# A change to a kernel

A Trainium2 kernel in raw Bass. Each change is traced through the code before it is run; then its result is given, and at the end why.

## The inputs

From the reference program:

~~~python
D_MODEL = 1024
BATCH = 1
SEQ = 2048
DEPTH = 2
DEC_BATCH = 1
DEC_SEQ = 64
PAST_LEN = 2048
CHUNK = 64
N_A_LAYERS = DEPTH // 2
N_B_LAYERS = DEPTH - N_A_LAYERS
D_RNN = D_MODEL
GATE_BLOCK = 256
N_GATE_BLOCKS = D_RNN // GATE_BLOCK
CONV_W = 4
LRU_C = 8.0
HEAD_DIM = 64
N_HEADS = D_MODEL // HEAD_DIM
N_KV = 2
GROUP = N_HEADS // N_KV
WINDOW = 128
WIN_CHUNKS = WINDOW // CHUNK
EPS = 1e-6
NEG = -1e30
kernel_name = "yoco_rglru_swa_sink_stream_step"
_drawn_inputs = setup_inputs
def setup_inputs(seed: int = 0) -> dict:
    key = jax.random.key(seed)
    ks = jax.random.split(key, 32)
    f32 = jnp.float32
    nrm = lambda k, shape, scale: jax.random.normal(k, shape, f32) * scale
    u = jax.random.uniform(ks[14], (N_A_LAYERS, D_RNN), f32, 0.9, 0.999)
    return {
        "x_prompt": nrm(ks[0], (BATCH, SEQ, D_MODEL), 1.0),
        "x_sample": nrm(ks[1], (DEC_BATCH, DEC_SEQ, D_MODEL), 1.0),
        "state_conv": nrm(ks[2], (N_A_LAYERS, DEC_BATCH, CONV_W - 1, D_RNN), 1.0),
        "state_rglru": nrm(ks[3], (N_A_LAYERS, DEC_BATCH, D_RNN), 0.5),
        "cache_k_win": nrm(ks[4], (DEC_BATCH, WINDOW, N_KV, HEAD_DIM), 1.0),
        "cache_v_win": nrm(ks[5], (DEC_BATCH, WINDOW, N_KV, HEAD_DIM), 1.0),
        "norm_a": 1.0 + nrm(ks[6], (N_A_LAYERS, D_MODEL), 0.02),
        "w_in_a": nrm(ks[7], (N_A_LAYERS, D_MODEL, 2 * D_RNN), D_MODEL ** -0.5),
        "conv_w": nrm(ks[8], (N_A_LAYERS, CONV_W, D_RNN), CONV_W ** -0.5),
        "conv_b": nrm(ks[9], (N_A_LAYERS, D_RNN), 0.02),
        "w_gate_x": nrm(ks[10], (N_A_LAYERS, N_GATE_BLOCKS, GATE_BLOCK, GATE_BLOCK), GATE_BLOCK ** -0.5),
        "b_gate_x": nrm(ks[11], (N_A_LAYERS, D_RNN), 0.02),
        "w_gate_a": nrm(ks[12], (N_A_LAYERS, N_GATE_BLOCKS, GATE_BLOCK, GATE_BLOCK), GATE_BLOCK ** -0.5),
        "b_gate_a": nrm(ks[13], (N_A_LAYERS, D_RNN), 0.02),
        "lru_lambda": jnp.log(u) - jnp.log1p(-u),
        "w_out_a": nrm(ks[15], (N_A_LAYERS, D_RNN, D_MODEL), D_RNN ** -0.5),
        "norm_kv": 1.0 + nrm(ks[16], (D_MODEL,), 0.02),
        "w_kv": nrm(ks[17], (D_MODEL, 2 * N_KV * HEAD_DIM), D_MODEL ** -0.5),
        "k_norm": 1.0 + nrm(ks[18], (HEAD_DIM,), 0.02),
        "norm_b": 1.0 + nrm(ks[19], (N_B_LAYERS, D_MODEL), 0.02),
        "w_in_b": nrm(ks[20], (N_B_LAYERS, D_MODEL, 2 * N_HEADS * HEAD_DIM), D_MODEL ** -0.5),
        "q_norm": 1.0 + nrm(ks[21], (N_B_LAYERS, HEAD_DIM), 0.02),
        "sinks": nrm(ks[22], (N_B_LAYERS, N_HEADS), 0.5),
        "w_out_b": nrm(ks[23], (N_B_LAYERS, N_HEADS * HEAD_DIM, D_MODEL), (N_HEADS * HEAD_DIM) ** -0.5),
    }
def setup_inputs(seed=0):
    import zlib
    import numpy as np
    out = dict(_drawn_inputs(seed))
    spreads = {}
    factors = {'b_gate_x': 7.186,
     'b_gate_a': 8.0,
     'norm_kv': 2.853,
     'k_norm': 2.835,
     'norm_b': 8.0,
     'q_norm': 8.0,
     'sinks': 8.0}
    for name, (base, spread) in spreads.items():
        noise = np.random.default_rng([zlib.crc32(name.encode()), seed]).standard_normal(out[name].shape)
        drawn = base * np.exp(spread * noise) if base else spread * noise
        out[name] = __import__('jax').numpy.asarray(drawn.astype(out[name].dtype))
    for name, factor in factors.items():
        out[name] = (out[name] * factor).astype(out[name].dtype)
    return out
~~~

## The kernel

This version passes the check below. Parts that the changes do not touch are left out, as marked.

~~~python
from contextlib import ExitStack
import concourse.bass as bass
from concourse import mybir
from concourse.alu_op_type import AluOpType as ALU
F32 = mybir.dt.float32
F32R = mybir.dt.float32r
ACT = mybir.ActivationFunctionType
AX = mybir.AxisListType
P = 128
D = 1024
NB = D // P
SAMPLE = 64
PROMPT = 2048
TOTAL = SAMPLE + PROMPT
# ... lines 15 to 20 left out
PT = 352
PN = TOTAL // PT
RT = 264
RN = TOTAL // RT
AT = 256
AN = PROMPT // AT
NG = 4
SLOTS_A, SLOTS_B, SLOTS_C = 8, 6, 2
UNITS_IN_A, UNITS_GATE, UNITS_OUT_A, UNITS_KV = 16, 4, 8, 2
U_A1 = 0
U_GATE = U_A1 + UNITS_IN_A
U_OUT_A = U_GATE + UNITS_GATE
U_KV = U_OUT_A + UNITS_OUT_A
U_B1 = U_KV + UNITS_KV
U_OUT_B = U_B1 + 16
# ... lines 36 to 50 left out
def known(s, low, high):
    return low <= s <= high if isinstance(s, int) else True
def cols(start, n):
    return bass.ds(start, n)
def build(nc, A):
    stack = ExitStack()
    with stack:
# ... lines 58 to 66 left out
        w_hi_a = sb("w_hi_a", [P, SLOTS_A, D], F32R)
        w_lo_a = sb("w_lo_a", [P, SLOTS_A, D], F32R)
# ... lines 69 to 99 left out
        phase_end = sem("phase_end")
# ... lines 101 to 103 left out
        w_hi_b = msb("w_hi_b", [P, SLOTS_B, D], F32R)
        w_lo_b = msb("w_lo_b", [P, SLOTS_B, D], F32R)
        def slot(k, extra=None):
            if k < SLOTS_A:
                return w_hi_a[:, k, :], w_lo_a[:, k, :]
            if k < SLOTS_A + SLOTS_B:
                return w_hi_b[:, k - SLOTS_A, :], w_lo_b[:, k - SLOTS_A, :]
            return extra[0][:, k - SLOTS_A - SLOTS_B, :], extra[1][:, k - SLOTS_A - SLOTS_B, :]
        def project_memory(tag, heads):
            with ExitStack() as own:
                b = tensors(own)
                m = Parts()
                m.tag, m.heads = tag, heads
                m.banks = [bank[(0 if heads else 4) + i] for i in range(4)]
                m.sum_bank = bank[4 if heads else 0]
                hi0, lo0 = b(f"{tag}_hi0", [P, NB, PT], F32R), b(f"{tag}_lo0", [P, NB, PT], F32R)
                m.x = b(f"{tag}_x", [P, 4 if heads else NB, PT])
                if heads:
                    m.sq, m.acc, m.std = b(f"{tag}_sq", [P, 1, PT]), b(f"{tag}_acc", [P, 1, PT]), b(f"{tag}_std", [P, PT])
                m.extra = (b(f"{tag}_w_hi", [P, SLOTS_C, D], F32R), b(f"{tag}_w_lo", [P, SLOTS_C, D], F32R))
                m.hi = [hi0, b(f"{tag}_hi1", [P, NB, PT], F32R)]
                m.lo = [lo0, b(f"{tag}_lo1", [P, NB, PT], F32R)]
                if heads:
                    m.q = b(f"{tag}_q", [P, 4, PT])
# ... lines 128 to 136 stand in the diff
            m.sq_added = sem(f"{tag}_sq_added")
            m.ms_done = sem(f"{tag}_ms_done")
            m.std_done = sem(f"{tag}_std_done")
            m.rstd_done = sem(f"{tag}_rstd_done")
            m.proj_done = sem(f"{tag}_proj_done")
            m.evacuated = sem(f"{tag}_evacuated")
            m.silu_done = sem(f"{tag}_silu_done")
            m.q2_done = sem(f"{tag}_q2_done")
            m.qms_done = sem(f"{tag}_qms_done")
            m.qstd_done = sem(f"{tag}_qstd_done")
            m.qrec_done = sem(f"{tag}_qrec_done")
            m.q_normed = sem(f"{tag}_q_normed")
            if not heads:
                m.halo_read, m.conv_step, m.conv_done = sem(f"{tag}_halo_read"), sem(f"{tag}_conv_step"), sem(f"{tag}_conv_done")
                m.halo_set = sem(f"{tag}_halo_set")
            m.x_loaded = sems(f"{tag}_x_loaded", m.x.shape[1])
# ... lines 153 to 159 stand in the diff
            r = Parts()
            r.xc = b("r_xc", [P, NG, 2, RT])
            r.xc_hi = b("r_xc_hi", [P, 2, 2, RT], F32R)
            r.xc_lo = b("r_xc_lo", [P, 2, 2, RT], F32R)
            r.ti = b("r_ti", [P, 2, 2, RT])
            r.tr = b("r_tr", [P, 2, 2, RT])
            r.a = b("r_a", [P, 2, 2, RT])
            r.th = b("r_th", [P, 2, 2, RT])
            r.y_hi = [b(f"r_y_hi{i}", [P, NB, RT], F32R) for i in range(2)]
            r.y_lo = [b(f"r_y_lo{i}", [P, NB, RT], F32R) for i in range(2)]
            r.k = b("r_k", [P, RT])
            r.v = b("r_v", [P, RT])
            r.std = b("r_std", [P, RT])
            r.rstd = b("r_rstd", [P, RT])
            r.acc = b("r_acc", [P, RT])
            r.k2 = b("r_k2", [P, RT])
            r.x1 = b("r_x1", [P, 2, RT])
            r.x1_hi = b("r_x1_hi", [P, 2, RT], F32R)
            r.x1_lo = b("r_x1_lo", [P, 2, RT], F32R)
            r.sq = b("r_sq", [P, 2, RT])
            r.sg = b("r_sg", [P, 2, 2, RT])
# ... lines 181 to 197 left out
        r.out_done = sem("r_out_done")
# ... lines 199 to 203 left out
        r.kv_mm = sem("r_kv_mm")
        r.ms_done = sem("r_ms_done")
# ... lines 206 to 216 left out
        b1 = project_memory("b1", True)
        b1.first_weights, b1.next_units = False, 8
        b1.source, b1.dst, b1.unit, b1.gain, b1.phase = A["x1"], (A["qn"], A["sgb"]), U_B1, G_B, 2
        mid.close()
        with ExitStack() as own:
            b = tensors(own)
# ... lines 223 to 236 left out
            b("m_gap", [P, 2 * SLOTS_B * D - used])
# ... lines 238 to 247 left out
        m.xres_loaded, m.stored = sems("m_xres_loaded", 2), sems("m_stored", 2)
# ... lines 249 to 268 left out
        m.out_done = sem("m_out_done")
# ... lines 270 to 275 left out
        def load_input(eng, m, s, blk):
# ... lines 277 to 279 left out
            eng.dma_start(m.x[:, blk % nx, :], m.source.rearrange("(b p) t -> p b t", p=P)[:, blk, cols(s * PT, PT)])\
               .then_inc(m.x_loaded[blk % nx], 16)
        def high_input(eng, m, s, par, blk):
            nx, n = m.x.shape[1], NB * s + blk
            eng.wait_ge(m.x_loaded[blk % nx], 16 * ((NB // nx) * s + blk // nx + 1))
            if blk == 0:
                need(eng, m.proj_done, 2 * NB * (s - 1))
            nc.scalar.activation(m.hi[par][:, blk, :], m.x[:, blk % nx, :], ACT.Copy,
                                 scale=vec[:, m.gain, blk:blk + 1]).then_inc(m.x_hi, 1)
            need(eng, m.sq_added, n)
            nc.scalar.activation(m.sq[:, 0, :], m.x[:, blk % nx, :], ACT.Square).then_inc(m.sq_done, 1)
        def low_input(eng, m, s, par, blk):
            nx, n = m.x.shape[1], NB * s + blk
            eng.wait_ge(m.x_hi, n + 1)
            nc.vector.scalar_tensor_tensor(out=m.lo[par][:, blk, :], in0=m.x[:, blk % nx, :],
                                           scalar=vec[:, m.gain, blk:blk + 1], in1=m.hi[par][:, blk, :].bitcast(F32),
                                           op0=ALU.mult, op1=ALU.subtract).then_inc(m.x_lo, 1)
            eng.wait_ge(m.sq_done, n + 1)
            if blk == 0:
                need(eng, m.ms_done, s)
                nc.vector.tensor_copy(m.acc[:, 0, :], m.sq[:, 0, :]).then_inc(m.sq_added, 1)
            else:
                eng.wait_ge(m.sq_added, n)
                nc.vector.tensor_tensor(m.acc[:, 0, :], m.acc[:, 0, :], m.sq[:, 0, :], ALU.add)\
                  .then_inc(m.sq_added, 1)
        def run_project(eng, m, body):
            if m.first_weights:
                body(0, 0)
            body(1, 1)
            with eng.Fori(0, (PN - 2) // 2) as i:
# ... lines 310 to 320 stand in the diff
                        t = s - 1
                        if j >= NB:
                            eng.wait_ge(m.silu_done, NB * t + j - NB + 1)
                        elif m.heads:
                            eng.wait_ge(m.q_normed, NB * t + j + 1)
                        else:
                            eng.wait_ge(m.conv_done, NB * t + j + 1)
                        dst = m.dst[j // NB].rearrange("(b p) t -> p b t", p=P)
                        eng.dma_start(dst[:, j % NB, cols(t * PT, PT)], m.out[:, place(j), :])\
                           .then_inc(m.stored[place(j)], 16)
            run_project(eng, m, body)
            for stored in m.stored:
                eng.wait_ge(stored, 16 * PN * NB // 2)
            eng.sem_inc(phase_end, 1)
        def project_scalar(eng, m, after):
            def body(s, par):
                t = s - 1
                if known(s, 1, PN):
                    eng.wait_ge(m.ms_done, t + 1)
                    need(eng, m.evacuated, 2 * NB * t)
                    nc.scalar.activation(m.std[:, :], m.sum_bank[:, 0:PT], ACT.Sqrt, scale=1.0 / D,
                                         bias=eps[:, 0:1]).then_inc(m.std_done, 1)
                for j in range(2 * NB):
                    if known(s, 1, PN):
                        if m.heads and j < NB:
# ... lines 346 to 350 left out
                    if blk is not None:
                        if m.heads and blk == 0 and isinstance(s, int) and s == 1:
                            eng.wait_ge(phase_end, 2)
                        high_input(eng, m, s, par, blk)
                    if known(s, 1, PN):
                        if m.heads and 2 <= j < NB + 2:
# ... lines 357 to 359 left out
                            nc.scalar.activation(m.qstd[:, :], bank[5 + q % 2][:, 0:PT], ACT.Sqrt,
# ... lines 361 to 365 left out
                    unit = project_unit(m, s, j)
                    if unit:
                        high_part(eng, *unit)
# ... lines 369 to 372 left out
        def decays(eng):
# ... lines 374 to 379 left out
            e, z, z2, acc, tmp = (lw[:, k, :] for k in (1, 2, 3, 4, 5))
# ... lines 381 to 384 left out
            step(nc.vector.memset(acc, 1.0 / (2 * LW_TERMS + 1)))
            for k in range(LW_TERMS - 1, -1, -1):
                step(nc.vector.tensor_tensor(acc, acc, z2, ALU.mult))
                step(nc.vector.tensor_scalar(acc, acc, 1.0 / (2 * k + 1), None, ALU.add))
            step(nc.vector.tensor_tensor(acc, acc, z, ALU.mult))
            step(nc.vector.tensor_scalar(tmp, vec[:, LAM, :], -1.0, 0.0, ALU.mult, ALU.max))
            step(nc.vector.scalar_tensor_tensor(out=tmp, in0=acc, scalar=2.0, in1=tmp, op0=ALU.mult, op1=ALU.add))
            nc.vector.tensor_scalar(neg_decay[:, :], tmp, -4.0, None, ALU.mult)
            nc.vector.tensor_scalar(decay[:, :], tmp, 4.0, None, ALU.mult).then_inc(lw_step, 1)
        def project_vector(eng, m, after):
            def norm_head(t, q):
# ... lines 396 to 398 left out
                need(eng, m.stored[place(q)], stored_before(t, q))
                nc.vector.tensor_tensor(m.out[:, place(q), :], m.q[:, q % 4, :], m.qstd[:, :], ALU.mult)\
                  .then_inc(m.q_normed, 1)
            def continue_input(s, par, j):
                blk = input_place(s, j)
                if blk is not None:
                    if m.heads and blk == 0 and isinstance(s, int) and s == 1:
                        eng.wait_ge(phase_end, 2)
                    low_input(eng, m, s, par, blk)
                unit = project_unit(m, s, j)
                if unit and unit[0] < VECTOR_UNITS:
                    low_part(eng, nc.vector, unit[0])
                after(s, j)
            def body(s, par):
                t = s - 1
                if known(s, 1, PN):
                    eng.wait_ge(m.std_done, t + 1)
                    nc.vector.reciprocal(m.std[:, :], m.std[:, :]).then_inc(m.rstd_done, 1)
                for j in range(2 * NB):
                    if known(s, 1, PN):
                        eng.wait_ge(m.rstd_done, t + 1)
                        eng.wait_ge(m.proj_done, 2 * NB * t + j + 1)
                        if m.heads and NB <= j < NB + 3:
                            norm_head(t, j - 3)
                        if j >= NB:
                            need(eng, m.stored[place(j)], stored_before(t, j))
                            dst = m.out[:, place(j), :]
                        elif m.heads:
# ... lines 427 to 431 left out
                        if m.heads and j < NB:
                            need(eng, m.q_normed, NB * t + j - 3)
                        nc.vector.tensor_tensor(dst, m.banks[j % 4][:, 0:PT], m.std[:, :], ALU.mult)\
                          .then_inc(m.evacuated, 1)
                        if m.heads and 3 <= j < NB:
                            norm_head(t, j - 3)
                    continue_input(s, par, j)
            def branch(s, t, j):
                n, q = NB * t + j, j % 2
                first = isinstance(t, int) and t == 0
                parts = ((0, 0, SAMPLE), (SAMPLE + HALO, SAMPLE, PT - SAMPLE)) if first else ((0, 0, PT),)
                need(eng, m.conv_done, n - 1)
                for w0, o, width in parts:
                    op = nc.vector.tensor_tensor(m.xb[:, q, w0 + HALO:w0 + HALO + width], m.banks[j % 4][:, o:o + width],
                                                 m.std[:, o:o + width], ALU.mult)
                op.then_inc(m.evacuated, 1)
                need(eng, m.halo_set, n - NB + 1)
# ... lines 449 to 455 left out
                need(eng, m.stored[place(j)], stored_before(t, j))
# ... lines 457 to 471 left out
                op.then_inc(m.conv_done, 1)
                if first:
                    nc.vector.tensor_copy(halo_sample[:, j, :], m.xb[:, q, SAMPLE:SAMPLE + HALO])
                    end = PT + HALO
                else:
                    end = PT
                nc.vector.tensor_copy(halo[:, j, :], m.xb[:, q, end:end + HALO]).then_inc(m.halo_set, 1)
            run_project(eng, m, body)
        def project_tensor(eng, m, after):
            def head_sum(t, q):
                eng.wait_ge(m.q2_done, NB * t + q + 1)
                need(eng, m.qstd_done, NB * t + q - 1)
                nc.tensor.matmul(bank[5 + q % 2][:, 0:PT], head_ones[:, :], m.q2[:, q % 2, :], start=True, stop=True)\
                  .then_inc(m.qms_done, 1)
            def body(s, par):
                if not known(s, 1, PN):
                    return
                t, tp = s - 1, 1 - par
                for j in range(2 * NB):
                    eng.wait_ge(w_split, m.unit + j + 1)
                    need(eng, m.evacuated, 2 * NB * t + j - 3)
                    w = slot(j, m.extra)
                    for n, (kt, (pw, px)) in enumerate((kt, q) for kt in range(NB) for q in three):
# ... lines 495 to 497 left out
                        mm = nc.tensor.matmul(m.banks[j % 4][:, 0:PT], w[pw][:, kt * P:(kt + 1) * P], x[:, kt, :],
                                              start=(n == 0), stop=(n == 3 * NB - 1))
                    mm.then_inc(m.proj_done, 1)
                    if j == 0:
                        eng.wait_ge(m.sq_added, NB * (t + 1))
                        need(eng, m.std_done, t)
                        nc.tensor.matmul(m.sum_bank[:, 0:PT], ones[:, :], m.acc[:, 0, :], start=True, stop=True)\
                          .then_inc(m.ms_done, 1)
                    after(s, j)
                    if m.heads and 2 <= j < NB + 2:
# ... lines 508 to 513 left out
        def slot_of(u):
            if u < U_GATE:
                return slot(u - U_A1, a1.extra)
            if u < U_B1:
                return slot(u - U_GATE)
            return slot(u - U_B1, b1.extra) if u < U_OUT_B else slot(u - U_OUT_B)
        def high_part(eng, u, freed=None, count=0):
            eng.wait_ge(raw_loaded[u % 2], 16 * (u // 2 + 1))
            if freed is not None:
                eng.wait_ge(freed, count)
            nc.scalar.activation(slot_of(u)[0], raw[:, u % 2, :], ACT.Copy).then_inc(w_high, 1)
        def low_part(eng, ops, u):
            high, low = slot_of(u)
            eng.wait_ge(w_high, u + 1)
            ops.tensor_tensor(low, raw[:, u % 2, :], high.bitcast(F32), ALU.subtract).then_inc(w_split, 1)
        def low_units(eng, first, end):
            for u in range(first, end):
                if u >= VECTOR_UNITS:
                    low_part(eng, nc.gpsimd, u)
                if u + 2 < UNITS:
                    load_unit(eng, u + 2)
        def place(j):
            return 2 * (j // NB) + j % 2
        def stored_before(t, j):
            return 16 * (NB // 2 * t + j % NB // 2)
        def input_place(s, j):
            blk = j if isinstance(s, int) and s == 0 else j - 3
            return blk if known(s, 0, PN - 1) and 0 <= blk < NB else None
        def project_unit(m, s, j):
            if not isinstance(s, int):
                return None
            if m.first_weights and s == 0 and j in (0, 2, 4, 6, 8):
# ... lines 546 to 570 stand in the diff
        sga_src = A["sga"].rearrange("(b p) t -> p b t", p=P)
        x_src = A["xT"].rearrange("(b p) t -> p b t", p=P)
        x1_dst = A["x1"].rearrange("(b p) t -> p b t", p=P)
        conv0 = A["conv0"].rearrange("(b p) t -> p b t", p=P)
        def back_pair(s, g):
            t, pair, lag = (s - 1, g - 2, 1) if g >= 2 else (s - 2, g + 2, 2)
            return (t, 2 * pair) if known(s, lag, RN - 1 + lag) else None
        EARLY = {(PN, 9): 0, (PN, 13): 1}
        def run_recurrent(eng, turn, last, after=None):
            def body(s, par):
                for g in range(NG):
                    if not (isinstance(s, int) and s == 0 and g < len(EARLY)):
                        turn(s, par, g)
                    if after:
                        after(s, g)
            run_steps(eng, 2, RN - 2, last, body)
        def ahead(s, par, g):
            if g < NG - 1:
                return (s, g + 1) if known(s, 0, RN - 1) else None
            return (s + 1, 0) if known(s, 0, RN - 2) else None
        def queries_inputs(s, g):
            at = {(RN, 2): (0,), (RN, 3): (1, 2), (RN + 1, 0): (3, 4), (RN + 1, 1): (5, 6, 7)}
            return at.get((s, g), ()) if isinstance(s, int) else ()
        def lagged(s, par, g, d):
            if g >= d:
                return (s, par, g - d) if known(s, 0, RN - 1) else None
            return (s - 1, 1 - par, g - d + NG) if known(s, 1, RN) else None
        def recurrent_sync(eng):
# ... lines 599 to 602 left out
            def load_gate(s, g):
                n, q = NG * s + g, g % 2
                need(eng, r.y_done, n - 1)
                eng.dma_start(r.sg[:, q, :, :], sga_src[:, 2 * g:2 * g + 2, cols(s * RT, RT)])\
                   .then_inc(r.sg_loaded[q], 16)
            def load_x(pair, q):
                t, blk = pair[0], pair[1] + q
                need(eng, r.x1_stored[q], 16 * (NB // 2 * t + blk // 2))
                need(eng, r.sq_done, NB * t + blk - 1)
                need(eng, r.x1_low, NB * t + blk - 1)
                eng.dma_start(r.x1[:, q, :], x_src[:, blk, cols(t * RT, RT)]).then_inc(r.x_loaded[q], 16)
            def store_x1(pair, q):
                t, blk = pair[0], pair[1] + q
                eng.wait_ge(r.resid_done, NB * t + blk + 1)
                eng.dma_start(x1_dst[:, blk, cols(t * RT, RT)], r.x1[:, q, :]).then_inc(r.x1_stored[q], 16)
            def body(s, par):
                for g in range(NG):
                    if isinstance(s, int) and (s, g) == (RN + 1, 3):
                        for stored in r.x1_stored:
                            eng.wait_ge(stored, 16 * RN * NB // 2)
                        eng.sem_inc(r.x1_free, 1)
                    pair = back_pair(s, g)
                    behind = back_pair(s, g + 1) if g < NG - 1 else back_pair(s + 1, 0)
                    if g < 2 and known(s, 1, RN - 1):
                        load_branch(s, g + 2)
                    if g >= 2 and known(s, 0, RN - 2):
# ... lines 629 to 635 stand in the diff
                    if pair:
                        store_x1(pair, 1)
                    if behind:
                        load_x(behind, 1)
                    if known(s, 2, RN + 1) and g == 3:
                        t = s - 2
                        eng.wait_ge(r.kv_read, 2 * (t + 1))
                        eng.dma_start(A["v"][:, cols(t * RT, RT)], r.v[:, :]).then_inc(r.v_stored, 16)
                        eng.wait_ge(r.k_done, t + 1)
                        eng.dma_start(A["k"][:, cols(t * RT, RT)], r.k[:, :]).then_inc(r.k_stored, 16)
                    if isinstance(s, int) and (s, g) == (RN, 2):
                        eng.wait_ge(r.y_low, NG * RN)
                        for stored in r.x1_stored:
                            eng.wait_ge(stored, 16 * NB)
                        for blk in range(4):
                            load_input(eng, b1, 0, blk)
                    for blk in {(RN, 3): (4,), (RN + 1, 0): (5, 6), (RN + 1, 1): (7,)}.get((s, g), ()) \
                            if isinstance(s, int) else ():
                        load_input(eng, b1, 0, blk)
            def start():
                eng.wait_ge(a1.proj_done, 2 * NB * (PN - 1))
                for stored in a1.stored[0:2]:
# ... lines 658 to 665 stand in the diff
            eng.wait_ge(r.h_kept, NG * RN)
            eng.dma_start(A["h_prompt"], h_last[:, :]).then_inc(misc_stored, 16)
            eng.dma_start(A["h_sample"], h_sample[:, :]).then_inc(misc_stored, 16)
            eng.wait_ge(misc_stored, 64)
            eng.wait_ge(r.v_stored, 16 * RN)
            eng.wait_ge(r.k_stored, 16 * RN)
            for i in range(2):
                eng.wait_ge(r.x1_stored[i], 16 * RN * NB // 2)
            eng.sem_inc(phase_end, 1)
        def recurrent_vector(eng):
            def high(s, g):
                n, q = NG * s + g, g % 2
                eng.wait_ge(r.xc_loaded[g], 16 * (s + 1))
                need(eng, r.gates_done, 4 * (n - 1))
                nc.vector.tensor_copy(r.xc_hi[:, q, :, :], r.xc[:, g, :, :]).then_inc(r.xc_high, 1)
            def one_minus(s, par, g):
                n, q = NG * s + g, g % 2
                eng.wait_ge(r.a2_done, n + 1)
                nc.vector.scalar_tensor_tensor(out=r.th[:, q, :, :], in0=r.tr[:, q, :, :], scalar=1.0,
                                               in1=r.th[:, q, :, :], op0=ALU.add, op1=ALU.mult).then_inc(r.m2_done, 1)
            def gated_input(s, par, g):
# ... lines 687 to 690 left out
            def scan(s, par, g):
                n, q = NG * s + g, g % 2
                first = isinstance(s, int) and s == 0
                eng.wait_ge(r.bx_done, n + 1)
                need(eng, r.h_kept, n - NG + 1)
                for blk in range(2):
                    c = 2 * g + blk
                    if first:
                        nc.vector.tensor_tensor_scan(r.th[:, q, blk, 0:SAMPLE], r.a[:, q, blk, 0:SAMPLE],
                                                     r.ti[:, q, blk, 0:SAMPLE], vec[:, H0, c:c + 1],
                                                     ALU.mult, ALU.add)
                        i = nc.vector.tensor_tensor_scan(r.th[:, q, blk, SAMPLE:RT], r.a[:, q, blk, SAMPLE:RT],
                                                         r.ti[:, q, blk, SAMPLE:RT], 0.0, ALU.mult, ALU.add)
                    else:
                        i = nc.vector.tensor_tensor_scan(r.th[:, q, blk, :], r.a[:, q, blk, :], r.ti[:, q, blk, :],
                                                         h_last[:, c:c + 1], ALU.mult, ALU.add)
                    i.then_inc(r.scan_done, 1)
                eng.wait_ge(r.scan_done, 2 * n + 2)
                if first:
                    nc.vector.tensor_copy(h_sample[:, 2 * g:2 * g + 2], r.th[:, q, :, SAMPLE - 1])
                nc.vector.tensor_copy(h_last[:, 2 * g:2 * g + 2], r.th[:, q, :, RT - 1]).then_inc(r.h_kept, 1)
# ... lines 712 to 719 stand in the diff
                t, blk = pair[0], pair[1] + q
                mth = NB * t + blk
                eng.wait_ge(r.out_done, mth + 1)
                eng.wait_ge(r.x_loaded[q], 16 * (NB // 2 * t + blk // 2 + 1))
                nc.vector.tensor_tensor(r.x1[:, q, :], bank[4 + q][:, 0:RT], r.x1[:, q, :], ALU.add)\
                  .then_inc(r.resid_done, 1)
                eng.wait_ge(r.resid_done, mth + 1)
                need(eng, r.kv_mm, mth - 1)
                nc.vector.tensor_scalar(r.x1_hi[:, q, :], r.x1[:, q, :], vec[:, G_KV, blk:blk + 1], None, ALU.mult)\
                  .then_inc(r.x1_high, 1)
                need(eng, r.sq_added, mth - 1)
                nc.vector.tensor_tensor(r.sq[:, q, :], r.x1[:, q, :], r.x1[:, q, :], ALU.mult).then_inc(r.sq_done, 1)
                eng.wait_ge(r.x1_high, mth + 1)
                nc.vector.scalar_tensor_tensor(out=r.x1_lo[:, q, :], in0=r.x1[:, q, :],
                                               scalar=vec[:, G_KV, blk:blk + 1], in1=r.x1_hi[:, q, :].bitcast(F32),
                                               op0=ALU.mult, op1=ALU.subtract).then_inc(r.x1_low, 1)
            def add_square(pair, q):
                t, blk = pair[0], pair[1] + q
                mth = NB * t + blk
                eng.wait_ge(r.sq_done, mth + 1)
                if blk == 0:
                    need(eng, r.ms_done, t)
                    nc.vector.tensor_copy(r.acc[:, :], r.sq[:, q, :]).then_inc(r.sq_added, 1)
                else:
                    eng.wait_ge(r.sq_added, mth)
                    nc.vector.tensor_tensor(r.acc[:, :], r.acc[:, :], r.sq[:, q, :], ALU.add).then_inc(r.sq_added, 1)
            def tail_read(t):
                eng.wait_ge(r.std_done, t + 1)
                need(eng, r.kv_read, 2 * t)
                nc.vector.reciprocal(r.rstd[:, :], r.std[:, :]).then_inc(r.rstd_done, 1)
                eng.wait_ge(r.rstd_done, t + 1)
                eng.wait_ge(r.kv_mm, NB * (t + 1))
# ... lines 752 to 758 left out
            def tail_norm(t):
                eng.wait_ge(r.kstd_done, t + 1)
                nc.vector.reciprocal(r.std[:, :], r.std[:, :]).then_inc(r.krec_done, 1)
                eng.wait_ge(r.krec_done, t + 1)
                nc.vector.scalar_tensor_tensor(out=r.k[:, :], in0=r.k[:, :], scalar=vec[:, KN, 0:1], in1=r.std[:, :],
                                               op0=ALU.mult, op1=ALU.mult).then_inc(r.k_done, 1)
            def turn(s, par, g):
# ... lines 766 to 780 left out
                if known(s, 2, RN + 1) and g == 2:
                    tail_read(s - 2)
                if known(s, 2, RN + 1) and g == 3:
# ... lines 784 to 788 left out
            def after_project(s, j):
                if isinstance(s, int) and (s, j) == (PN, NB):
                    decays(eng)
                if isinstance(s, int) and (s, j) in ((PN, 7), (PN, 12)):
                    turn(0, 0, 0 if j == 7 else 1)
            def after_slot(s, g):
                for blk in queries_inputs(s, g):
                    low_input(eng, b1, 0, 0, blk)
            project_vector(eng, a1, after_project)
            run_recurrent(eng, turn, RN + 2, after_slot)
            eng.wait_ge(r.x1_free, 1)
        def recurrent_scalar(eng):
# ... lines 801 to 825 left out
            def turn(s, par, g):
# ... lines 827 to 831 left out
                if known(s, 2, RN + 1) and g == 2:
                    eng.wait_ge(r.ms_done, t + 1)
                    need(eng, r.k_done, t)
                    nc.scalar.activation(r.std[:, :], bank[5][:, 0:RT], ACT.Sqrt, scale=1.0 / D,
                                         bias=eps[:, 0:1]).then_inc(r.std_done, 1)
                if known(s, 2, RN + 1) and g == 3:
                    eng.wait_ge(r.rstd_done, t + 1)
                    eng.wait_ge(r.kms_done, t + 1)
                    nc.scalar.activation(r.std[:, :], bank[5][:, 0:RT], ACT.Sqrt, scale=1.0 / HEAD,
                                         bias=eps[:, 0:1]).then_inc(r.kstd_done, 1)
                if known(s, 0, RN - 1):
                    gates(s, g)
                for unit in recurrent_units(s, g):
                    high_part(eng, *unit)
            def after_project(s, j):
                if isinstance(s, int) and (s, j) in EARLY:
                    turn(0, 0, EARLY[s, j])
            def after_slot(s, g):
                for blk in queries_inputs(s, g):
                    high_input(eng, b1, 0, 0, blk)
            project_scalar(eng, a1, after_project)
            run_recurrent(eng, turn, RN + 2, after_slot)
        def recurrent_gpsimd(eng):
# ... lines 855 to 866 left out
                eng.wait_ge(r.y_high, n + 1)
                nc.gpsimd.tensor_tensor(r.y_lo[par][:, 2 * g:2 * g + 2, :], r.th[:, q, :, :],
                                        r.y_hi[par][:, 2 * g:2 * g + 2, :].bitcast(F32), ALU.subtract)\
                  .then_inc(r.y_low, 1)
            def scan_input(s, par, g):
                n, q = NG * s + g, g % 2
                eng.wait_ge(r.ix_done, n + 1)
                eng.wait_ge(r.mult_done, n + 1)
                nc.gpsimd.tensor_tensor(r.ti[:, q, :, :], r.ti[:, q, :, :], r.th[:, q, :, :], ALU.mult)\
                  .then_inc(r.bx_done, 1)
            def turn(s, par, g):
                one, two = lagged(s, par, g, 1), lagged(s, par, g, 2)
                if isinstance(s, int) and (s, g) == (0, 0):
                    low(0, 0)
                if ahead(s, par, g):
                    low(*ahead(s, par, g))
                if two:
                    output(*two)
                if one:
                    scan_input(*one)
            low_units(eng, 0, U_GATE + 7)
# ... lines 888 to 895 stand in the diff
                eng.wait_ge(w_split, U_GATE + g + 1)
                eng.wait_ge(r.xc_low, n + 1)
                w, x = slot(g), (r.xc_hi, r.xc_lo)
                for mat in range(2):
                    for ob in range(2):
                        need(eng, r.gates_read, 4 * (n - 1) + 2 * mat + ob + 1)
                        for i, (kt, (pw, px)) in enumerate((kt, c) for kt in range(2) for c in three):
                            at = (mat * 2 + kt) * 2 * P + ob * P
                            mm = nc.tensor.matmul(bank[2 * mat + ob][:, 0:RT], w[pw][:, at:at + P],
                                                  x[px][:, q, kt, :], start=(i == 0), stop=(i == 5))
                        mm.then_inc(r.gates_done, 1)
            def kv(t, blk):
                mth = NB * t + blk
                eng.wait_ge(r.x1_low, mth + 1)
                if blk == 0:
                    need(eng, r.kv_read, 2 * t)
                    eng.wait_ge(w_split, U_KV + 2)
                for o in range(2):
                    w = slot(UNITS_GATE + UNITS_OUT_A + o)
                    for i, (pw, px) in enumerate(three):
                        mm = nc.tensor.matmul(bank[6 + o][:, 0:RT], w[pw][:, blk * P:(blk + 1) * P],
                                              (r.x1_hi, r.x1_lo)[px][:, blk % 2, :],
                                              start=(blk == 0 and i == 0), stop=(blk == NB - 1 and i == 2))
                mm.then_inc(r.kv_mm, 1)
            def out(t, tp, blk):
# ... lines 921 to 929 left out
                w = slot(UNITS_GATE + blk)
# ... lines 931 to 933 left out
                mm.then_inc(r.out_done, 1)
            def token_sum(t):
                eng.wait_ge(r.sq_added, NB * (t + 1))
                eng.wait_ge(r.resid_done, NB * (t + 1))
                nc.tensor.matmul(bank[5][:, 0:RT], ones[:, :], r.acc[:, :], start=True, stop=True)\
                  .then_inc(r.ms_done, 1)
# ... lines 940 to 945 left out
            def turn(s, par, g):
                pair, tail = back_pair(s, g), known(s, 2, RN + 1)
                if isinstance(s, int) and (s, g) == (0, 0):
                    eng.wait_ge(a1.std_done, PN)
                if isinstance(s, int) and (s, g) == (1, 2):
                    eng.wait_ge(a1.evacuated, 2 * NB * PN)
# ... lines 952 to 959 left out
                if tail and g == 3 and known(s, 2, RN):
                    key_sum(s - 2, False)
                if known(s, 0, RN - 1):
# ... lines 963 to 966 left out
            def after_project(s, j):
                if isinstance(s, int) and (s, j) in EARLY:
                    turn(0, 0, EARLY[s, j])
# ... lines 970 to 972 left out
            project_tensor(eng, a1, after_project)
            run_recurrent(eng, turn, RN + 2)
            eng.wait_ge(r.gates_read, 4 * NG * RN)
            project_tensor(eng, b1, after_queries)
# ... lines 977 to 995 left out
        def out_block(s, i):
            if i == 0:
                return (s - 2, 7) if known(s, 3, LAST) else None
            return (s - 1, i - 1) if known(s, 2, LAST - 1) else None
        def attention_sync(eng):
# ... lines 1001 to 1024 left out
                    eng.dma_start(m.sg[0][:, :, 0:SAMPLE], sgb_src[:, :, 0:SAMPLE]).then_inc(m.sg_loaded[0], 16)
                else:
                    eng.dma_start(m.sg[par][:, :, :], sgb_src[:, :, cols((s - 1) * AT + SAMPLE, AT)])\
                       .then_inc(m.sg_loaded[par], 16)
            def start():
                eng.wait_ge(b1.proj_done, 2 * NB * (PN - 1))
                eng.wait_ge(b1.x_lo, NB * PN)
                eng.wait_ge(b1.sq_done, NB * PN)
                for stored in b1.stored:
                    eng.wait_ge(stored, 16 * NB // 2)
                tile(0, 0)
                tile(1, 1)
            def body(s, par):
                for i in range(units(s)):
                    ob = out_block(s, i)
                    if ob:
                        load_residual(*ob)
                    if i == 1 and known(s, 1, AN - 1):
                        tile(s + 1, 1 - par)
                        tile_gate(s + 1, 1 - par)
            def load_residual(ts, blk):
                nth = NB * (ts - 1) + blk
# ... lines 1047 to 1053 stand in the diff
            run_attention(eng, body)
            load_residual(AN - 1, 7)
            for blk in range(NB):
                need(eng, m.added, NB * (AN - 1) + blk - 1)
                eng.dma_start(m.xres[:, blk % 2, 0:AT], x1_dst[:, blk, TOTAL - AT:TOTAL])\
                   .then_inc(m.xres_loaded[blk % 2], 16)
                eng.dma_start(m.xres[:, blk % 2, AT:AT + SAMPLE], x1_dst[:, blk, 0:SAMPLE])\
                   .then_inc(m.xres_loaded[blk % 2], 16)
            for q in range(2):
                eng.wait_ge(m.stored[q], 16 * (4 * (AN - 1) + 8))
            eng.wait_ge(misc_stored, 160)
        def run_attention(eng, body):
            for s in range(4):
                body(s, s % 2)
            with eng.Fori(0, (AN - 4) // 2) as i:
                body(i * 2 + 4, 0)
                body(i * 2 + 5, 1)
            body(AN, 0)
        def loaded(eng, s, par):
            eng.wait_ge(m.tile_loaded[par], s * 56 + (112 if par == 0 else 56))
        def valid(s, i):
            return WINDOW - CHUNK * (i // 2) if isinstance(s, int) and s == 1 and i < 4 else 0
        def attention_tensor(eng):
# ... lines 1077 to 1132 left out
            def output(ts, tp, blk, width):
# ... lines 1134 to 1143 left out
                mm.then_inc(m.out_done, 1)
# ... lines 1145 to 1157 left out
            eng.wait_ge(b1.evacuated, 2 * NB * PN)
# ... lines 1159 to 1166 left out
        def attention_vector(eng):
# ... lines 1168 to 1223 left out
            def add(ts, blk, width):
                nth, q = NB * (ts - 1) + blk, blk % 2
                eng.wait_ge(m.out_done, nth + 1)
                eng.wait_ge(m.xres_loaded[q], residual_count(ts, blk))
                each = 2 if isinstance(ts, int) and ts == AN else 1
                need(eng, m.stored[q], 16 * (4 * (ts - 1) + each * (blk // 2)))
                nc.vector.tensor_tensor(m.out[:, q, 0:width], out_bank(ts, blk)[:, 0:width], m.xres[:, q, 0:width], ALU.add)\
                  .then_inc(m.added, 1)
            def body(s, par):
                for i in range(units(s)):
# ... lines 1234 to 1245 left out
                    if i == units(s) - 2 and known(s, 0, AN - 1):
                        scale_keys(s + 1, 1 - par)
            def after_project(s, j):
                if isinstance(s, int) and (s, j) == (PN, 12):
# ... lines 1250 to 1252 left out
            project_vector(eng, b1, after_project)
# ... lines 1254 to 1270 left out
        def attention_scalar(eng):
            def store(ts, blk, width):
                nth = NB * (ts - 1) + blk
                eng.wait_ge(m.added, nth + 1)
                eng.dma_start(y_dst[:, blk, cols((ts - 1) * AT + SAMPLE, AT)], m.out[:, blk % 2, 0:AT])\
                   .then_inc(m.stored[blk % 2], 16)
                if width > AT:
                    eng.dma_start(y_dst[:, blk, 0:SAMPLE], m.out[:, blk % 2, AT:width]).then_inc(m.stored[blk % 2], 16)
# ... lines 1279 to 1346 left out
        def _(eng):
# ... lines 1348 to 1354 left out
            low_units(eng, U_B1, UNITS)
            attention_gpsimd(eng)
        @block.scalar
        def _(eng):
# ... lines 1359 to 1364 left out
            project_scalar(eng, b1, nothing)
# ... lines 1366 to 1396 left out
def layout(inputs):
# ... lines 1398 to 1408 left out
    def heads(v):
        return np.tile(np.tile(v, 2)[:, None], (1, NB))
    vec = np.stack([blocks(g["norm_a"][0]), blocks(g["norm_kv"]), blocks(g["norm_b"][0]), blocks(g["b_gate_x"][0]),
                    blocks(g["b_gate_a"][0]), blocks(g["lru_lambda"][0]), blocks(g["conv_b"][0]),
                    blocks(g["state_rglru"][0, 0]), heads(g["k_norm"]), heads(g["q_norm"][0])]
# ... lines 1414 to 1449 left out
~~~

## The check

Each version is built for the chip and then run in the instruction-level simulator with its race detector on. The run must end, and the outputs must be finite and agree with the reference within bounds. A version can fail by a data race, a semaphore race, a deadlock, NaN or inf, wrong values, a read of memory that it has not written, or a refusal by the build. The simulator fills memory that was never written with NaN and refuses most reads of bytes that still belong to an earlier tile. The race detector takes semaphore waits and drains, with what follows from them, as order. Queue order serves between TensorE's matmuls and transposes, except in the row-tile case below; on another engine it does not order a compute instruction's write after an earlier compute instruction's read, whatever the distance. It also counts as data races, when nothing orders them, two engines on one PSUM bank and 32-partition quadrant, reads included; two matmuls from different row tiles of one tiling mode into one bank and quadrant; and two Pool instructions in which different Q7 cores both read or both write the same 16 partitions, the cores being counted from each operand's start partition. A wait on an engine's compute instruction covers its earlier compute instructions. Most reads of SBUF or PSUM bytes last written under another tensor's name are refused, padding included.

## Change 1, to the kernel above

~~~diff
--- before.py
+++ after.py
@@ -128,9 +128,11 @@
                     m.q2 = b(f"{tag}_q2", [P, 2, PT])
                     m.qstd = b(f"{tag}_qstd", [P, PT])
                 else:
-                    m.sq, m.acc, m.std = b(f"{tag}_sq", [P, 1, PT]), b(f"{tag}_acc", [P, 1, PT]), b(f"{tag}_std", [P, PT])
+                    m.std = b(f"{tag}_std", [P, PT])
+                m.out = b(f"{tag}_out", [P, 4, PT])
+                if not heads:
                     m.xb = b(f"{tag}_xb", [P, 2, PT + 2 * HALO])
-                m.out = b(f"{tag}_out", [P, 4, PT])
+                    m.sq, m.acc = b(f"{tag}_sq", [P, 1, PT]), b(f"{tag}_acc", [P, 1, PT])
             m.x_hi = sem(f"{tag}_x_hi")
             m.x_lo = sem(f"{tag}_x_lo")
             m.sq_done = sem(f"{tag}_sq_done")
@@ -153,7 +155,7 @@
             m.stored = sems(f"{tag}_stored", m.out.shape[1])
             return m
         a1 = project_memory("a1", False)
-        a1.first_weights, a1.next_units = True, UNITS_GATE + UNITS_OUT_A + UNITS_KV
+        a1.first_weights, a1.next_units = True, 11
         a1.source, a1.dst, a1.unit, a1.gain, a1.phase = A["xT"], (A["xc"], A["sga"]), U_A1, G_A, 0
         with ExitStack() as own:
             b = tensors(own)
@@ -310,11 +312,11 @@
                 body(i * 2 + 2, 0)
                 body(i * 2 + 3, 1)
             body(PN, PN % 2)
-        def project_sync(eng, m, start=None):
+        def project_sync(eng, m, starts):
             def body(s, par):
-                if start and isinstance(s, int) and s == PN:
-                    start()
                 for j in range(2 * NB):
+                    if isinstance(s, int) and s == PN and j in starts:
+                        starts[j]()
                     if known(s, 0, PN - 1) and j < NB:
                         load_input(eng, m, s, j)
                     if known(s, 1, PN):
@@ -546,25 +548,26 @@
                 return (m.unit + j // 2,)
             if m.first_weights and s == 1 and j + 5 < 2 * NB:
                 return (m.unit + 5 + j,)
-            if not m.first_weights and s == 1 and j in (2, 4):
-                return m.unit + SLOTS_A + SLOTS_B + j // 2 - 1, r.out_done, NB * RN
+            if not m.first_weights and s == 1 and 1 <= j <= 7:
+                return m.unit + 8 + j, r.kv_mm, NB * RN
             if s == PN and 1 <= j <= m.next_units:
                 k = j - 1
                 return m.unit + 2 * NB + k, m.proj_done, 2 * NB * (PN - 1) + k + 1
             return None
         def recurrent_units(s, g):
-            places = {(RN, 0): 0, (RN, 1): 2, (RN, 3): 4, (RN + 1, 0): 6, (RN + 1, 1): 8, (RN + 1, 2): 10,
-                      (RN + 1, 3): 12}
-            if not isinstance(s, int) or (s, g) not in places:
+            own = {(0, 3): 11, (1, 0): 12, (1, 1): 13}
+            behind = {(RN, 0): (0, 1), (RN, 2): (2,), (RN, 3): (3, 4), (RN + 1, 0): (5,), (RN + 1, 1): (6, 7),
+                      (RN + 1, 3): (8,)}
+            if not isinstance(s, int):
                 return []
+            if (s, g) in own:
+                return [(U_GATE + own[s, g], a1.proj_done, 2 * NB * PN)]
             out = []
-            for k in (places[s, g], places[s, g] + 1):
+            for k in behind.get((s, g), ()):
                 if k < UNITS_GATE:
                     freed, count = r.gates_done, 4 * NG * RN
-                elif k < UNITS_GATE + UNITS_OUT_A:
+                else:
                     freed, count = r.out_done, NB * (RN - 1) + k - UNITS_GATE + 1
-                else:
-                    freed, count = r.kv_mm, NB * RN
                 out.append((U_B1 + k, freed, count))
             return out
         xc_src = A["xc"].rearrange("(b p) t -> p b t", p=P)
@@ -629,7 +632,7 @@
                         load_branch(s + 1, g - 2)
                     if pair:
                         store_x1(pair, 0)
-                    if known(s, 0, RN - 1):
+                    if known(s, 0, RN - 1) and not (isinstance(s, int) and s == 0 and g < 2):
                         load_gate(s, g)
                     if behind:
                         load_x(behind, 0)
@@ -658,8 +661,14 @@
                     eng.wait_ge(stored, 16 * NB // 2)
                 for g in range(NG):
                     load_branch(0, g)
-            project_sync(eng, a1, start)
-            eng.wait_ge(a1.halo_set, NB * PN)
+            def start_gates():
+                eng.wait_ge(a1.ms_done, PN)
+                eng.wait_ge(a1.halo_set, NB * PN)
+                for stored in a1.stored[2:4]:
+                    eng.wait_ge(stored, 16 * NB // 2)
+                load_gate(0, 0)
+                load_gate(0, 1)
+            project_sync(eng, a1, {0: start, NB: start_gates})
             run_steps(eng, 2, RN - 2, RN + 2, body)
             for state, name in ((halo_sample, "conv_sample"), (halo, "conv_prompt")):
                 eng.dma_start(A[name].rearrange("(b p) t -> p b t", p=P), state[:, :, :]).then_inc(misc_stored, 16)
@@ -712,8 +721,6 @@
             def y_high(s, par, g):
                 n, q = NG * s + g, g % 2
                 eng.wait_ge(r.y_done, n + 1)
-                if isinstance(s, int) and (s, g) == (0, 0):
-                    eng.wait_ge(phase_end, 1)
                 need(eng, r.out_done, NB * (s - 1))
                 nc.vector.tensor_copy(r.y_hi[par][:, 2 * g:2 * g + 2, :], r.th[:, q, :, :]).then_inc(r.y_high, 1)
             def residual(pair, q):
@@ -888,8 +895,11 @@
             turn(0, 0, 0)
             low_units(eng, U_GATE + 7, U_GATE + 11)
             turn(0, 0, 1)
-            low_units(eng, U_GATE + 11, U_B1)
-            run_recurrent(eng, turn, RN + 1)
+            def after_slot(s, g):
+                if isinstance(s, int) and s < RN:
+                    for unit in recurrent_units(s, g):
+                        low_units(eng, unit[0], unit[0] + 1)
+            run_recurrent(eng, turn, RN + 1, after_slot)
         def recurrent_tensor(eng):
             def gates(s, g):
                 n, q = NG * s + g, g % 2
@@ -1047,7 +1057,7 @@
                 need(eng, m.added, nth - 1)
                 eng.dma_start(m.xres[:, blk % 2, 0:AT], x1_dst[:, blk, cols((ts - 1) * AT + SAMPLE, AT)])\
                    .then_inc(m.xres_loaded[blk % 2], 16)
-            project_sync(eng, b1, start)
+            project_sync(eng, b1, {0: start})
             eng.wait_ge(b1.proj_done, 2 * NB * PN)
             tile_gate(0, 0)
             tile_gate(1, 1)
~~~

### Trace

1. The diff, hunk by hunk.
 - `project_memory`: for a1, the order `sq, acc, std, xb, out` becomes `std, out, xb, sq, acc`. b1 still gets `q, q2, qstd, out`.
 - `a1.next_units`: 14 becomes 11.
 - `project_sync`: one `start` becomes a table `starts`, called inside the j loop at s == PN.
 - `project_unit`: b1 takes units 39..45 at s = 1, j = 1..7, behind `r.kv_mm`.
 - `recurrent_units`: units 27, 28, 29 at (0,3), (1,0), (1,1); b1 units k = 0..8 near RN.
 - `recurrent_sync`: `load_gate(0,0)` and `(0,1)` move into `start_gates` at j = 8 of s = PN, touching `r.sg`.
 - `y_high`: `phase_end >= 1` is removed.
 - `recurrent_gpsimd`: units 27..29 are split in `after_slot`.
 - b1: `{0: start}`.

2. Layout, bytes per partition from the common base. PT = 352, so PN = 6; RT = 264, so RN = 8; HALO is taken as CONV_W-1 = 3. a1: hi0 0, lo0 11264, x 22528, w_hi 33792, w_lo 41984, hi1 50176, lo1 61440, std 72704, out 74112, xb 79744, sq 82624, acc 84032, end 85440. The a1 total is unchanged. r: xc 0, xc_hi 8448, xc_lo 12672, ti 16896, tr 21120, a 25344, th 29568, y_hi 33792 and 42240, y_lo 50688 and 59136, k 67584, v 68640, std 69696, rstd 70752, acc 71808, k2 72864, x1 73920, x1_hi 76032, x1_lo 78144, sq 80256, sg 82368..86592. So `r.sg` now lies over the last 240 bytes of a1.xb, and over a1.sq and a1.acc; it no longer lies over a1.out.

3. Can the early `load_gate` overwrite live bytes? `start_gates` waits `a1.ms_done >= 6`. That increment comes from the sum matmul reading acc at s = 6, j = 0, which itself waits `sq_added >= 48`, so the last square has been read. xb ends with the `halo` copy, `.then_inc(m.halo_set, 1)`, once per j, 8 per step, 48 in all; the wait is `NB * PN` = 48. Everything under sg is finished. Bytes 85440..86592 belong to no a1 tensor. Closed by those two waits.

4. Is the DRAM source written? `load_gate(0, g)` reads columns 0..263 of sga. Tile t = 0 stores columns 0..351 for j = 8..15, four stores in each of places 2 and 3, giving 64 each; the wait is `16 * NB // 2` = 64. Could a later store fill that count? An out slot is rewritten only after `need(eng, m.stored[place(j)], stored_before(t, j))`, so stores in one place are serial. The Trainium skill's warning about two DMAs in flight on one semaphore does not bite here.

5. Can `start_gates` block for ever? It stands before the store of j = 8, after stores j = 0..7 were issued. `halo_set` 48 comes from the vector branch of j = 7, which needs slots freed by stores already issued. Vector's `turn(0,0,0)` comes after that branch and its xc load was issued in `start` at j = 0. Later vector evacuations wait on stores of earlier steps only. No cycle.

6. Second use of sg: the loop skips (0,0) and (0,1). `load_gate(0,2)` has n = 2 and needs `y_done >= 1`, as before. Increments of `sg_loaded` stay one per use.

7. What did `phase_end >= 1` protect? y_hi[0] (33792..42240) covers a1.w_hi, the extra slots read by j = 14 and 15 of t = 5; y_hi[1] reaches hi1. Does the new early sg load let `y_high(0,0)` run before those matmuls? The `turn` lines are left out, but `y_done` comes from gpsimd's `output`, run on `lagged(..., 2)`, first at (0,2). Had the vector met `y_high` at its early turns j = 7 or 12, the old wait would have held back evacuations that phase_end needs. So it runs after `project_vector`, where vector has executed `eng.wait_ge(m.proj_done, 2 * NB * t + j + 1)` for t = 5, j = 15, that is 96. All a1 matmuls are complete. Weight writers of slots 14 and 15 precede through `w_split`. y_lo follows `y_high` on gpsimd.

8. Other overlaps the removed wait may have covered. a1.out (74112..79744) lies under x1, x1_hi and x1_lo; a1.std under acc, k2 and x1. x1 is loaded by sync after project_sync ends on `eng.wait_ge(stored, 16 * PN * NB // 2)`, which implies the silu and evacuation of every block, hence all std reads. x1_hi, x1_lo, sq and acc are written by vector after `r.x_loaded`, which carries that order and also the `halo_set` wait on sync (r.sq lies over xb). k2 belongs to the later key tail. Closed by `r.x_loaded`.

9. Units 27..29. Scalar issues `high_part` with `a1.proj_done >= 96`; slots 11, 12, 13 were last read by a1 at j = 11..13, so they are free. Raw data: gpsimd at u = 25 loads 27, at 26 loads 28, at 27 loads 29, at 28 and 29 loads 30 and 31. gpsimd splits 27 after its turn (0,3), 28 after (1,0), 29 after (1,1), the scalar order. For (0,3), scalar needs gates of (0,3), whose `low` gpsimd made at (0,2): no cycle. The out blocks begin at (1,2) and kv(0,0) waits `w_split >= 30`, supplied by (1,1). Lines 921 to 929 are left out. `VECTOR_UNITS` is also unseen; a value above 27 would strand these splits, but the earlier recurrence units had no vector split either, so only 27..29 depend on it.

10. b1 weights. k = 0..3 wait for gates_done 128. k = 4 at (8,3) waits out_done 57, with out block 0 at (8,2). k = 5 at (9,0): 58. k = 6, 7 at (9,1): 59, 60. k = 8 at (9,3): 61, block 4 at (9,0). Each count is the reader of that slot. Unit 32 at (8,2) needs gpsimd to have left its recurrence; its step-8 outputs end at (8,1), depending on nothing later.

11. Units 39..45 at b1 s = 1 wait `kv_mm >= 64`, which tensor reaches before `project_tensor(eng, b1, ...)`. Slots 9..13 held out and kv weights, all read by then. Slots 14 and 15 are b1.extra at 32384..48768, over the end of r.th, y_hi[0] and part of y_hi[1]; kv needs resid_done, hence all out matmuls, which need y_low, hence every th read. Tensor j = 9 waits unit 39, made at scalar j = 1, which needs only earlier projections. Units 30..45 are covered once each: 9 + 7 = 16. The `phase_end >= 2` wait at j = 3 depends on the recurrence and on tensor's b1 work at j = 0.

12. b1's `{0: start}` runs before j = 0, as before. `after_slot` on gpsimd tests `isinstance(s, int) and s < RN`, so loop steps and b1 units produce nothing there.

13. The riskiest new access is the sg DMA over xb, sq and acc during the last a1 step; `halo_set >= 48` and `ms_done >= 6` close it. The removed phase wait is replaced by vector's own proj_done 96 and by sync's final stored waits. No fault was found; what remains open is the left-out w_split lines and `VECTOR_UNITS`. The forecast is a pass.

Verdict before the run: it passes the check (chance of passing: 84 in 100).

### Result

The version passed the check.

## Why change 1 passed

A near version failed with a data race:

~~~text
RaceCondition: Single-core race (core 0)
WRITE(r_sg) without proper synchronization with prior op READ(a1_xb) which is DVE instruction #546, but this WRITE is only synchronized with DVE instructions through #545. The current op is SDMA packets on HWDGE queue of SP (qSPDynamicHW) engines 0,1,2,3,4,5,6,7,8,9,10,11,12,13,14,15 (#143 on engine 0).
Prior Instruction I-9043 : DVE TensorCopy out=[dt.float32@halo_set+21:[[24, 128], [1, 3]]] in=[dt.float32@a1_xb_set+710:[[716, 128], [1, 3]]]  update:S[a1_halo_set]++1
[cut]
~~~

From that version to this one:

~~~diff
--- before.py
+++ after.py
@@ -664,5 +664,5 @@
             def start_gates():
                 eng.wait_ge(a1.ms_done, PN)
-                eng.wait_ge(a1.conv_done, NB * PN)
+                eng.wait_ge(a1.halo_set, NB * PN)
                 for stored in a1.stored[2:4]:
                     eng.wait_ge(stored, 16 * NB // 2)
@@ -670,5 +670,4 @@
                 load_gate(0, 1)
             project_sync(eng, a1, {0: start, NB: start_gates})
-            eng.wait_ge(a1.halo_set, NB * PN)
             run_steps(eng, 2, RN - 2, RN + 2, body)
             for state, name in ((halo_sample, "conv_sample"), (halo, "conv_prompt")):
~~~

The easiest break is the early gate load. After the reorder, `r.sg` begins at byte 82368 and `a1.xb` ends at 82608, with a1's `sq` and `acc` behind it, so `load_gate(0, 0)` writes the last 240 bytes of xb during a1's final step. `eng.wait_ge(a1.halo_set, NB * PN)` waits for 48, which the last halo copy posts; `eng.wait_ge(a1.ms_done, PN)` covers acc and, through `sq_added`, sq.

The near version waited for `conv_done` there and for `halo_set` only after `project_sync`, too late for that DMA. In `branch` the copy `nc.vector.tensor_copy(halo[:, j, :], ...)` follows the instruction that posts `conv_done` and still reads xb. The message names that copy, DVE #546, with order only through #545. Its offset 710 is 358 + 352: q = 1 and column PT, bytes 82584 to 82596, inside sg. `halo_set+21` is j = 7.

The deciding rule comes from the message and the stated check: a wait on an engine's compute instruction covers that engine's compute instructions only up to the one that posts it. With the wait on the copy itself, the later wait was redundant and could go. The removed `phase_end` wait is covered by the vector's own `proj_done` 96.

On a chip. No chip run of this version is shown, and a pass in the simulator leaves that open.

The trace in hindsight. The forecast was right. Step 3 decided it, naming the `halo` copy as the last reader of xb and 48 as its count; the near version's message confirms that.

Step 5 is false in "Later vector evacuations wait on stores of earlier steps only": for t = 5, j = 10, `stored_before` gives 16 * (4 * 5 + 1) = 336, which includes the same step's store of j = 8. No cycle follows, since `start_gates` needs only ms_done 6, halo_set 48 and stores of t = 0.

The counts of steps 7, 10 and 11 recount correctly. Steps 7 and 9 leaned on left-out lines: the place of `y_high` in `turn`, the `w_split` wait in `out`, and `VECTOR_UNITS`. The pass settles these doubts for the simulator.

To carry over. When a DMA is moved ahead into memory that a retiring tensor shares, wait on the semaphore of that tensor's last reader, not of its main computation: a short copy issued after the counted instruction still reads the bytes.
